# A change to a kernel

A Trainium2 kernel in raw Bass. Each change is traced through the code before it is run; then its result is given, and at the end why.

## The inputs

From the reference program:

~~~python
D_MODEL = 1024
BATCH = 1
SEQ = 512
DEPTH = 1
HEAD_DIM = 64
GRID_W = 64
NA_HEADS = 8
NA_KH = 8
NA_KW = 16
DIL_CONFIGS = ((128, 1), (512, 4), (2048, 16))
DIL_HEADS_PER_GROUP = 4
DIL_HEADS = DIL_HEADS_PER_GROUP * len(DIL_CONFIGS)
DIL_QBLOCK = 64
ROT_DIM = HEAD_DIM // 4
ROPE_THETA = 500000.0
D_FF = -(-8 * D_MODEL // (3 * 256)) * 256
EPS = 1e-6
NEG_INF = -1e30
WA = NA_HEADS * HEAD_DIM
WB = DIL_HEADS * HEAD_DIM
WB_OUT = DIL_HEADS_PER_GROUP * HEAD_DIM
W_IN = 3 * WA + 3 * WB + 2 * D_MODEL
f32 = jnp.float32
DEPTH_2 = 2
CTX_LEN = 256
N_MIXERS = 2
NORM_EPS = 1e-6
ATTN_HEADS = 16
ATTN_KV_HEADS = 4
HEAD_DIM_2 = D_MODEL // ATTN_HEADS
ATTN_GROUP = ATTN_HEADS // ATTN_KV_HEADS
Q_WIDTH = ATTN_HEADS * HEAD_DIM_2
KV_WIDTH = ATTN_KV_HEADS * HEAD_DIM_2
QKV_WIDTH = Q_WIDTH + 2 * KV_WIDTH
AXIS_DIM = HEAD_DIM_2 // 2
ROPE_THETA_2 = 10000.0
Q_BLOCK = 128
HGRN_WIDTH = D_MODEL
HGRN_EXPAND = 128
HGRN_HEADS = HGRN_WIDTH // HGRN_EXPAND
HGRN_DK = HGRN_EXPAND
def setup_inputs(seed=0):
    out = dict(first_inputs(seed))
    for name, value in second_inputs(seed + 1).items():
        if name != "x":
            out[name + "_2"] = value
    return out
def setup_inputs(seed=0):
    import zlib
    import numpy as np
    out = dict(_drawn_inputs(seed))
    spreads = {}
    factors = {'b_ada': 3.108,
     'g_norm1': 8.0,
     'g_norm2': 3.509,
     'b_gate': 8.0,
     'g_qa': 8.0,
     'g_ka': 8.0,
     'g_qb': 8.0,
     'g_kb': 8.0,
     'rpb': 8.0,
     'ctx_2': 4.189,
     'norm_mix_w_2': 3.746,
     'norm_ffn_w_2': 2.685,
     'attn_q_norm_2': 8.0,
     'attn_k_norm_2': 8.0,
     'hgrn_out_norm_2': 24.217}
    for name, (base, spread) in spreads.items():
        noise = np.random.default_rng([zlib.crc32(name.encode()), seed]).standard_normal(out[name].shape)
        drawn = base * np.exp(spread * noise) if base else spread * noise
        out[name] = __import__('jax').numpy.asarray(drawn.astype(out[name].dtype))
    for name, factor in factors.items():
        out[name] = (out[name] * factor).astype(out[name].dtype)
    return out
~~~

## The kernel

This version passes the check below. Parts that the changes do not touch are left out, as marked.

~~~python
from collections import namedtuple
from contextlib import ExitStack
import numpy as np
import concourse.bass as bass
from concourse import mybir
F32 = mybir.dt.float32
F32R = mybir.dt.float32r
BF16 = mybir.dt.bfloat16
U8 = mybir.dt.uint8
ALU = mybir.AluOpType
ACT = mybir.ActivationFunctionType
AX = mybir.AxisListType
NT = 512
# ... lines 14 to 20 left out
USZ = 1024
# ... lines 22 to 103 left out
class Ring:
# ... lines 105 to 107 left out
    def peek(self):
        return self.cells[self.n % len(self.cells)]
# ... lines 110 to 151 left out
GSum = namedtuple("GSum", "s1 s2 hi lo t_in t_add t_free t_hi t_lo")
# ... lines 153 to 179 left out
class Waiter:
    def __init__(self, eng, sems):
        self.eng, self.sems, self.seen = eng, sems, {}
    def wait_ge(self, *toks):
        most = {}
        for name, v in flat(toks):
            most[name] = max(most.get(name, 0), v)
        for name, v in most.items():
            if v > self.seen.get(name, 0):
                self.seen[name] = v
                self.eng.wait_ge(self.sems[name], v)
def build_program(nc, t_in, out):
# ... lines 192 to 195 left out
    def tick(name, n=1):
        count[name] = count.get(name, 0) + n
# ... lines 198 to 210 left out
    def place(name, shape, dt, at):
        return nc.alloc_sbuf_tensor_at(name, shape, dt, offset=at)
# ... lines 213 to 216 left out
    XL, _ = fixed("XL", 8 * NT)
    XC, XC_at = fixed("XC", 8 * NC)
    HLh, _ = fixed("HLh", 8 * NT, F32R)
    HLl, _ = fixed("HLl", 8 * NT, F32R)
# ... lines 221 to 226 left out
    CONST, _ = fixed("CONST", 640)
    COL, _ = fixed("COL", NCOLS)
    MOD1, _ = fixed("MOD1", 48)
    MOD2, _ = fixed("MOD2", 96)
    MOD3, _ = fixed("MOD3", 96)
    COEF, _ = fixed("COEF", 48)
    SMALL, _ = fixed("SMALL", 16)
    ROPE, _ = fixed("ROPE", 1024)
    LBS, _ = fixed("LBS", 40)
    AR = base[0]
# ... lines 237 to 263 left out
    def getunit(src, rows, cols):
        u = Unit()
        u.key = (src, rows, cols)
# ... lines 267 to 269 left out
        shape = lambda t: t[:, 0:u.sz].rearrange("p (k n) -> p k n", k=u.nk)
        u.buf = RAW[u.k % NRAW][:, 0:u.sz]
        u.w, u.hi, u.lo = shape(RAW[u.k % NRAW]), shape(SHI[u.k % NSPL]), shape(SLO[u.k % NSPL])
# ... lines 273 to 282 left out
    def getada(src, m, cell):
        u = Unit()
        u.key, u.nk, u.n = (src, m), 1, USZ
# ... lines 286 to 293 left out
    def with_splits(steps):
        at, p = [], 0
        for u in units:
            if u.k < NSPL:
                p = first_splits[u.k]
            if u.k >= NSPL:
                p = max(p, units[u.k - NSPL].rel_at, first_splits[min(u.k, 6)])
                if u.key[0] == "w_in":
                    p = max(p, min(units[u.k - NSPL].rel_at + 1, u.first_at))
            assert p <= u.first_at, (u.key, p, u.first_at)
# ... lines 304 to 307 left out
        at.sort(key=lambda q: q[0])
        done, n = [], 0
        for i, st in enumerate(steps):
            while n < len(at) and at[n][0] <= i:
                done.append(at[n][1])
                n += 1
            done.append(st)
        return done
    def load_order():
# ... lines 317 to 320 left out
        return sorted([(u.at, u) for u in adas + units] + own[1:], key=lambda p: p[0])
# ... lines 322 to 334 left out
    emitted = set()
    def after(key):
        while key not in emitted:
            yield "wait"
    def note(key):
        emitted.add(key)
        return
        yield
    def weave(*pairs):
        left = [[g, w, 0.0, False] for g, w in pairs]
        now = 0.0
        while left:
            known = len(emitted)
            for p in sorted(left, key=lambda q: q[2]):
# ... lines 349 to 357 left out
                break
            else:
                assert len(emitted) > known, "every sequence waits for another"
    def run(gen):
        for _ in gen:
            pass
    def main_with(bg, main, every):
        for i, _ in enumerate(main, 1):
# ... lines 366 to 378 left out
        for _ in range(n):
# ... lines 380 to 465 left out
        for s, _ in sq.apart:
# ... lines 467 to 482 left out
    def proj(u, c0, parts):
        toks = []
        for o, h, rdy, t_free in parts:
            for k in range(0, u.nk, 2):
# ... lines 487 to 489 left out
                work[0] += 3 * sum(h[j][0].shape[1] for j in range(k, min(k + 2, u.nk)))
# ... lines 491 to 530 left out
    def pipelined(jobs):
        tail = iter(())
        for job in jobs:
            while True:
                try:
                    got = next(job)
                except StopIteration as end:
                    new = end.value or iter(())
                    break
# ... lines 540 to 552 left out
    def headnorm(sq, bank, src, t_mm, T, gain, W, dst, t_dfree, views=None):
# ... lines 554 to 566 left out
    def roped(n, t_n, T, perm, W, dst, t_dfree, t_rope, dview=None, xview=None):
# ... lines 568 to 604 left out
    def attention(items, W, finish):
        st, exps, dgs = {}, {}, {}
        def s1(pair):
            mms, t_q, used = [], [], []
            for it in pair:
                mm, t = it["scores"]()
                work[0] += 2 * sum(at.stop - at.start for at, _, _ in mm)
                mms.append(mm)
                t_q += t
                used.append((it["e"](), W["m"].next(), scores.next()))
            n = pair[0]["n"]
            masks, t_mask = zip(*(it.get("mask", (None, None)) for it in pair))
            t_mm, t_max, t_exp = tick("p_score", 2), tick("v_max", 2), tick("a_exp", 2)
            put(Score(mms, [ps.ap[:, 0:n] for _, _, ps in used], [e.ap[:, 0:n] for e, _, _ in used],
                      [m.ap for _, m, _ in used], masks, t_q, [ps.free for _, _, ps in used], t_mm,
                      [e.free for e, _, _ in used], [m.free for _, m, _ in used], t_mask, t_max, t_exp))
            for h, (it, (e, m, ps)) in enumerate(zip(pair, used)):
                one = lambda t: (t[0], t[1] - 1 + h)
                ps.free = [one(t_max) if masks[h] else one(t_exp)]
                if "masked" in it:
                    it["masked"](one(t_max))
                st[id(it)] = (e, one(t_exp))
                exps[id(it)] = (m, one(t_exp))
                it["scored_by"](t_mm)
        def s2(pair):
            es, t_es = zip(*(st[id(it)] for it in pair))
            nk = pair[0]["n"] // 128
            wide = W["pt"].peek().ap.shape[1] >= 2 * pair[0]["n"]
            cells = [W["pt"].next()] * 2 if wide else [W["pt"].next(), W["pt"].next()]
            at = (0, nk) if wide else (0, 0)
            blocks = [(h, j) for h in range(2) for j in range(nk)]
            step = 4 if wide else 3
            toks = [[], []]
            for n0 in range(0, 2 * nk, step):
                part = blocks[n0:n0 + step]
                hs = sorted({h for h, _ in part})
                b = take()
                flip[0] ^= 1
                on = "a" if flip[0] else "v"
                work[0] += 256 * len(part)
                t_mm, t2 = tick("p_flip"), tick(on + "_flip")
                p, (h0, j0) = cells[hs[0]], part[0]
                dst = p.ap[:, 128 * (at[h0] + j0):128 * (at[h0] + j0 + len(part))]
                put(Flip([es[h].ap[:, 128 * j:128 * j + 128] for h, j in part], b.ap, dst, on, [t_es[h] for h in hs],
                         b.free, t_mm, p.free, t2))
                give(b, t2)
                for h in hs:
                    toks[h].append(t2)
                    es[h].free = [t_mm]
                yield
            for h, it in enumerate(pair):
                st[id(it)] = (cells[h], at[h], toks[h])
        def shares(it):
            m, t_exp = exps.pop(id(it))
            d = W["dg"].next()
            t_rec, t = tick("v_rec"), tick("a_share")
            put(Share(m.ap, d.ap, t_exp, t_rec, d.free, t))
            m.free = [t]
            d.rdy = [t]
            dgs[id(it)] = d
        def s3(pair):
            ps, at, toks = zip(*(st.pop(id(it)) for it in pair))
            ds = [dgs.pop(id(it)) for it in pair]
            nk = pair[0]["n"] // 128
            b = take()
            vals = [[it["values"](j) for j in range(nk)] for it in pair]
            work[0] += 512 * nk + 512
            t_mm = tick("p_pv")
            put(Pv([p.ap[:, 128 * a:128 * (a + nk)] for p, a in zip(ps, at)], nk, b.ap, [[v for v, _ in vs] for vs in vals], [d.ap for d in ds], list(toks),
                   vals[0][0][1], [d.rdy for d in ds], b.free, t_mm))
            for c in (*ps, *ds):
                c.free = [t_mm]
            return b, t_mm
        def normed(b, t_mm):
            o = W["o"].next()
            t_rb, t = tick("a_rb"), tick("v_onorm")
            put(OutNorm(b.ap, o.ap, t_mm, o.free, t_rb, t))
            give(b, t)
            return o, t
        pairs = [items[i:i + 2] for i in range(0, len(items), 2)]
        n = len(pairs)
# ... lines 686 to 698 stand in the diff
            if read:
# ... lines 700 to 712 stand in the diff
        o.free = [t1, t2]
        return [t1, t2]
    def gates(layer, part, ctxv=0):
        return lambda m: (mod(layer, part, m, ctxv), mtok(layer, 8 * part + m))
    def halves(W):
        out = {}
        for name in "rf":
            cells = [Cell(c.ap[:, a:a + 256], c.free) for c in W[name].cells for a in range(0, c.ap.shape[1] - 255, 256)]
            out[name] = Ring([])
            out[name].cells = cells
        return out
    ready = {}
    def projected(src, cols, srcs):
        if (src, cols) in ready:
            for _ in range(6):
                yield
            return ready.pop((src, cols))
        u = getunit(src, ktiles(0, 8), cols)
        bs = [take() for _ in srcs]
        toks = yield from proj(u, 0, [(b.ap[:, 0:T], hh, rdy, b.free) for b, (c0, T, hh, rdy) in zip(bs, srcs)])
        release(u, toks[-1])
        return bs, toks
    def sums(us, wide, hid, part, gate, st, last):
        for m in range(8):
            u, c = us[128 * m // wide], 128 * m % wide
            b = take()
            terms = [(u.hi[:, k, c:c + 128], u.lo[:, k, c:c + 128], hid[k].hi[:, part.c0:part.c0 + part.T],
                      hid[k].lo[:, part.c0:part.c0 + part.T], hid[k].rdy) for k in range(u.nk)]
            work[0] += 3 * part.T * u.nk
            t = tick("p_mm")
            put(Chunk(b.ap[:, 0:part.T], terms, True, True, [u.tok] + b.free, t))
            gc, t_g = gate(m)
            t2 = tick("v_res")
            put(Resid(part.x[m], b.ap[:, 0:part.T], gc, part.T, t, t_g, part.x_rdy[m], t2))
            part.x_rdy[m] = [t2]
            give(b, t2)
            if last and c + 128 == wide:
                release(u, t)
            square(st, m, part.x[m], [t2])
            yield
        if last:
            for h in hid:
                h.free = [t]
    def normed_part(part, st, cf, t_cf, shift, W, hfree, scaled=None):
        W = {"f": scaled or W["f"]}
        rs = rstd(st)
        yield
        late = None
        for k in range(9):
            if k < 8:
                now = norm_tile(k, part.x, part.x_rdy, part.T, rs, cf[k], t_cf, *shift(k), W, part.h, hfree)
            if late:
                norm_low(*late, W, part.h, part.h_rdy, hfree)
            late = now
            yield
    def turnover(us, wide, hid, accs, others, norm_of, keys, wait):
        side, starts, now = [], [], 0
        st = accs[-1][2]
        st.late, st.split = [st.f.cells.pop() for _ in range(3)], 5
        held, scaled = [], None
        if keys:
            room = 8 - sum(1 + ctx for _, _, ctx in keys)
            for _, _, st in accs[max(0, len(accs) - room):]:
                held.append(take())
                st.bank = Cell(held[-1].ap[:, 0:st.T], held[-1].free)
            if room - len(held) > 1:
                spare = [take() for _ in range(room - len(held))]
                scaled = Ring([])
                scaled.cells = [Cell(b.ap[:, 0:256], b.free) for b in spare]
                held += spare
        def beside():
            while side:
                if next(side[0], "end") != "end":
                    return
                side.pop(0)
                starts.pop(0)
        for n, (part, gate, st) in enumerate(accs):
            for _ in sums(us, wide, hid, part, gate, st, n == len(accs) - 1):
                if starts and now >= starts[0]:
                    beside()
# ... lines 793 to 800 left out
        done = {}
        for part in parts:
            for group in (tiles[0:2], tiles[2:3]):
                for k in range(8):
                    while side and not part.h_rdy[k]:
                        beside()
                    for u, bl, bc in group:
# ... lines 808 to 815 left out
                        if t:
                            done[(u.k, part.c0 >= NT)] = t
# ... lines 818 to 822 left out
        for b in held:
            give(b, all_now())
        for (src, cols, ctx), (u, bl, bc) in zip(keys, tiles):
            ready[(src, cols)] = ([bl, bc], [done[(u.k, False)], done[(u.k, True)]]) if ctx else ([bl], [done[(u.k, False)]])
# ... lines 827 to 837 left out
    def marked(items, needs, name):
        items[0]["needs"] = needs
        items[-1]["scored"] = name + " scored"
        items[-1]["done"] = name + " done"
# ... lines 842 to 866 left out
    W = arena({"va": (1, 4 * 512, F32, 4), "qa": (4, 512, F32, 4), "vb": (1, 3 * 4 * 256, F32, 4),
               "qb": (6, 512, F32, 4), "mk": (1, 1536, F32, 4), "bi": (5, 384, F32, 4), "e": (4, 384, F32, 4),
               "f": (4, 512, F32, 4), "pt": (3, 768, F32, 4), "r": (2, 512, F32, 4), "o": (2, 128, F32, 4), "dg": (2, 128, F32, 4),
# ... lines 870 to 881 left out
    early = slots([Cell(place(f"early{i}", [128, USZ], F32, AR + 4 * USZ * i)[:, :]) for i in range(12)])
    for i, c in enumerate(ada_cells + early):
        c.at = 6.5 + 0.01 * i
    loads = {m: ada_load(0, m, c) for m, c in zip(first, [None] * 2 + early)}
    st = Stats(NT, W)
    st.bank = Cell(PS[:, 1024:1536])
    st.late, st.split = [*W["pt"].cells, *W["f"].cells], 1
# ... lines 889 to 977 left out
    def na_qk(j, which):
# ... lines 979 to 984 left out
        def tail():
# ... lines 986 to 991 left out
            emitted.add(f"{which} {j}")
# ... lines 993 to 1050 left out
    def dl_qk(j, g, which):
# ... lines 1052 to 1056 left out
        def tail():
# ... lines 1058 to 1065 left out
            emitted.add(f"dilated {which} {g} {j}")
# ... lines 1067 to 1135 left out
    for j in range(4):
        dense += [after(f"na {j - 2} scored")] if j > 1 else []
# ... lines 1138 to 1145 left out
    dense += [after("na 3 done"), qb2_cells()]
# ... lines 1147 to 1155 left out
    def merge(W, hid):
        for p in range(4):
# ... lines 1158 to 1188 left out
            for q in range(2):
                (s1, t1), (s2, t2) = sgs[(q, 0)], sgs[(q, 8)]
                h = hs[q]
                t3, t4, t5 = tick("v_gsum"), tick("a_ghi"), tick("v_glo")
                put(GSum(s1.ap, s2.ap, h.hi, h.lo, [t1, t2], t3, h.free, t4, t5))
                s2.free = [t3]
                s1.free = [t4, t5]
# ... lines 1196 to 1201 left out
    def ffn(W, hid, li, srcs, accs):
        done = 0
# ... lines 1204 to 1211 left out
        for i in range(FT):
# ... lines 1213 to 1235 left out
            if i in groups[done] and i == groups[done][-1] and done < 5:
                pend.append(done)
                done += 1
# ... lines 1239 to 1244 left out
    W = arena({"hh": (6, 512, F32R, 4), "hl": (6, 512, F32R, 4), "f": (4, 512, F32, 4), "r": (2, 512, F32, 4)}, blk, c_at)
# ... lines 1246 to 1278 left out
        for i, _ in enumerate(main):
# ... lines 1280 to 1297 left out
    W = arena({"f": (4, 512, F32, 4), "r": (2, 512, F32, 4), "hh": (2, TT, F32R, 4), "hl": (2, TT, F32R, 4),
               "q": (2, TT, F32, 4), "k": (2, TT, F32, 4), "v": (1, 6 * 256, F32, 4), "e": (4, TT, F32, 4),
               "pt": (2, 2 * TT, F32, 4), "o": (2, 128, F32, 4), "dg": (2, 128, F32, 4), "m": (8, 8, F32, 4)}, blk, c_at)
    hid = hids(W)
    cat = [(0, NT, hl, hl_rdy), (NT, NC, hc, hc_rdy)]
    def qk2(cell, cols, g, name):
        if ("qkv", cols) in ready:
            (b1, b2), (t1, t2) = ready.pop(("qkv", cols))
            yield
            s1 = squared(b1.ap, t1, NT, W)
        else:
# ... lines 1309 to 1311 left out
            s1 = squared(b1.ap, t1, NT, W)
# ... lines 1313 to 1317 left out
        emitted.add(name + " projected")
        def tail():
            yield
            n = W["f"].next()
            t5 = headnorm(s1, b1, b1.ap, t1, NT, g, W, n.ap, n.free)
# ... lines 1323 to 1329 left out
            emitted.add(name)
# ... lines 1331 to 1375 left out
        for _ in range(n):
# ... lines 1377 to 1385 left out
    for i in range(8):
        if i < 7:
            dense += [after(f"att {i - 1} scored")] if i > 0 else []
            dense += [qtile(i + 1)]
        if 0 < i < 7:
            dense += [after(f"att {i - 1} done"), out2(i - 1, hid[(i - 1) % 2]), note(f"out2 {i - 1}")]
# ... lines 1392 to 1410 left out
    W = arena({"hh": (6, TT, F32R, 4), "hl": (6, TT, F32R, 4), "f": (4, TT, F32, 4), "r": (2, 512, F32, 4)}, all_now(), c_at)
    hid = hids(W)
    def with_mask(main):
        for i, _ in enumerate(main):
# ... lines 1415 to 1424 left out
    W = arena({"v": (1, 6 * 256, F32, 4), "xy": (4, 2 * TT, F32, 4), "kk": (2, TT, F32, 4), "q": (2, NT, F32, 4),
               "sg": (2, NT, F32, 4), "t": (2, TT + 1, F32, 4), "ek": (1, TT + 1, F32, 4), "eq": (1, NT, F32, 4),
               "R": (1, 2 * NT, F32, 4), "A": (1, NT, F32, 4), "kt": (1, TT + 1, F32, 4), "S": (4, 128, F32, 4),
               "f": (1, NT, F32, 4), "r": (1, NT, F32, 4), "hh": (2, NT, F32R, 4), "hl": (2, NT, F32R, 4),
               "pe": (4, 8, F32, 4), "de": (4, 8, F32, 4)}, blk)
# ... lines 1430 to 1439 left out
    def hgate(h, d):
        if h > 1:
            yield from after(f"levels {h - 2}")
        bs, toks = yield from projected("hin", seg(2048 + 1024 * d + 128 * h, 128), cat)
        if h > 0:
            yield from after(f"diag {h - 1}")
# ... lines 1446 to 1448 left out
        for b, t, (c0, T, _, _) in zip(bs, toks, cat):
# ... lines 1450 to 1455 left out
        def tail():
# ... lines 1457 to 1471 left out
            emitted.add(f"gate {h} {d}")
# ... lines 1473 to 1475 left out
    def hq(h):
        if h > 1:
            yield from after(f"levels {h - 2}")
# ... lines 1479 to 1485 left out
        emitted.add(f"q {h} of the mixer")
        yield
    def hg(h):
        if h > 1:
            yield from after(f"head {h - 2}")
# ... lines 1491 to 1499 left out
        emitted.add(f"g {h} of the mixer")
        yield
    def hscan(h, O):
# ... lines 1503 to 1531 left out
        def read(d, n, S, eq, t_eq):
# ... lines 1533 to 1546 left out
        for d in range(2):
            _, _, pend, dec, t_pd = H[(h, d)]
            S = []
            for n, i in enumerate(order[d]):
# ... lines 1551 to 1561 left out
                if n > 2:
                    read(d, n - 3, S[n - 2], eq, t_eq)
# ... lines 1564 to 1566 left out
            read(d, 2, S[3], eq, t_eq)
# ... lines 1568 to 1570 left out
            t = read(d, 3, S[4], eq, t_eq)
# ... lines 1572 to 1576 left out
    def hlevels(h, At, a_tok):
        q = H[("q", h)]
        cells = [H[(h, d)][0] for d in range(2)]
        done = {}
        def left(lv):
# ... lines 1582 to 1598 left out
            done[lv] = (R, t_exp, t_q, on)
        def upper(lv):
            R, t_exp, t_q, on = done[lv]
            if on == "v":
                put(LevB(R.ap[:, NT:2 * NT], q.ap, [t_exp, q.rdy], t_q))
        def right(lv):
            R, t_exp, t_q, on = done[lv]
# ... lines 1606 to 1623 left out
    def hhead(h):
        if h == 6:
            heads_pace[0] = 0.75
        yield from after(f"gate {h} 0")
        yield from after(f"gate {h} 1")
        yield from after(f"q {h} of the mixer")
# ... lines 1630 to 1638 left out
        emitted.add(f"diag {h}")
        yield
        yield
        if h == 0:
            yield from after("g 0 of the mixer")
# ... lines 1644 to 1657 left out
        yield from after(f"v {h // 2} of the mixer")
# ... lines 1659 to 1670 left out
        emitted.add(f"levels {h}")
        def tail():
# ... lines 1673 to 1690 left out
            yield from after(f"g {h} of the mixer")
            if 1 < h < 6:
                yield from after(f"out of heads {h // 2 * 2 - 2}")
            sg, hs = H[("g", h)], heads_out[h]
            if h > 5:
                yield from after("gate 7 1")
# ... lines 1697 to 1707 left out
            emitted.add(f"head {h}")
            yield
        return tail()
    def hwo(h0, stats=()):
        yield from after(f"head {h0 + 1}")
        yield from accum(lambda c0: ([getunit("hwo", ktiles(h0, 2), seg(c0, 512))], 512),
                         heads_out[h0:h0 + 2], [lat_part(gates(2, 2, 0))], stats)
        emitted.add(f"out of heads {h0}")
    def hwo6():
        yield from after("head 6")
        yield from accum(lambda c0: ([getunit("hwo", ktiles(6, 1), seg(0, 1024))], 1024), heads_out[6:7],
                         [lat_part(gates(2, 2, 0))])
    def hv(p):
        c = vcell[p % 2]
        if p > 1:
            yield from after(f"head {2 * p - 3}")
# ... lines 1724 to 1726 left out
        emitted.add(f"v {p} of the mixer")
# ... lines 1728 to 1747 left out
    W = arena({"hh": (6, NT, F32R, 4), "hl": (6, NT, F32R, 4), "f": (4, NT, F32, 4), "r": (2, 512, F32, 4)}, all_now())
# ... lines 1749 to 1763 left out
    with ExitStack() as ctx:
        S = {}
# ... lines 1766 to 1783 left out
        def _(eng):
# ... lines 1785 to 1843 left out
            def gsum(st):
                a.wait_ge(st.t_add, st.t_free)
                eng.activation(st.hi, st.s1, ACT.Copy).then_inc(S["a_ghi"], 1)
# ... lines 1847 to 1925 left out
        def _(eng):
# ... lines 1927 to 1936 left out
            def square_(st):
                if st.on == "g":
                    g.wait_ge(st.t_acc)
                    eng.tensor_tensor(st.acc, st.acc, st.out, ALU.add).then_inc(S["g_sqadd"], 1)
            def hrope(st):
# ... lines 1942 to 1948 left out
                eng.tensor_tensor(d, x, r, ALU.add).then_inc(S["g_rope"], 1)
# ... lines 1950 to 1952 left out
            def gate_x(st):
                g.wait_ge(st.t_y[0:2])
                g.wait_ge(st.t_free)
                eng.tensor_tensor(st.y, st.x, st.lnk, ALU.add if st.back else ALU.subtract).then_inc(S["g_y"], 1)
            def diag_k(st):
                g.wait_ge(st.t_in, st.t_free)
                eng.tensor_tensor(st.out, st.a, st.b, ALU.add).then_inc(S["g_diag"], 1)
# ... lines 1960 to 1973 left out
        def _(eng):
# ... lines 1975 to 1989 left out
            def norm_b(st):
                v.wait_ge(st.t_hi, st.t_nf, st.t_hfree)
                eng.scalar_tensor_tensor(out=st.lo, in0=st.x, scalar=st.bias, in1=st.hi.bitcast(F32), op0=ALU.add,
                                         op1=ALU.subtract).then_inc(S["v_nlo"], 1)
            def ada_(st):
# ... lines 1995 to 1997 left out
                for j, c in enumerate(st.cs):
                    if j < n - 1:
                        v.wait_ge(st.t_dfree)
                    eng.tensor_tensor_reduce(w if j == n - 1 else st.dump, c, w, 1.0, st.bias, ALU.mult, ALU.add,
                                             st.mod[:, j:j + 1]).then_inc(S["v_ada"], 1)
            def coef_(st):
                v.wait_ge(st.t_mod)
                eng.scalar_tensor_tensor(out=st.out, in0=st.scale, scalar=1.0, in1=st.gain, op0=ALU.add,
# ... lines 2006 to 2021 left out
            def score(st):
                for h in range(2):
                    v.wait_ge((st.t_mm[0], st.t_mm[1] - 1 + h), st.t_mfree[h])
                    low = st.m[h][:, 1:2]
                    if st.mask[h] is not None:
                        v.wait_ge(st.t_mask[h], st.t_efree[h])
                        eng.tensor_tensor_reduce(st.e[h], st.ps[h], st.mask[h], -1.0, 3e38, ALU.add, ALU.min,
# ... lines 2029 to 2044 left out
            def gsum(st):
                v.wait_ge(st.t_in)
                eng.tensor_tensor(st.s1, st.s1, st.s2, ALU.add).then_inc(S["v_gsum"], 1)
                v.wait_ge(st.t_hi, st.t_add, st.t_free)
                eng.tensor_tensor(st.lo, st.s1, st.hi.bitcast(F32), ALU.subtract).then_inc(S["v_glo"], 1)
            def resid(st):
                v.wait_ge(st.t_mm, st.t_gate, st.t_x)
                eng.scalar_tensor_tensor(out=st.x, in0=st.src, scalar=st.gate, in1=st.x, op0=ALU.mult,
                                         op1=ALU.add).then_inc(S["v_res"], 1)
# ... lines 2054 to 2064 left out
            def lowerb(st):
# ... lines 2066 to 2071 left out
                eng.tensor_tensor(LB[:, 3, :], LB[:, 1, :], LB[:, 2, :], ALU.add).then_inc(S["v_lb"], 1)
# ... lines 2073 to 2078 left out
                eng.tensor_tensor(LB[:, 2, :], LB[:, 1, :], LB[:, 2, :], ALU.add).then_inc(S["v_lb"], 1)
# ... lines 2080 to 2082 left out
                eng.tensor_scalar(LB[:, 4, :], LB[:, 0, :], -1.0, 1.0, ALU.mult, ALU.add).then_inc(S["v_lb"], 1)
# ... lines 2084 to 2086 left out
            def gate_f(st):
                v.wait_ge(st.t_in)
                eng.tensor_scalar(st.a, st.a, st.omc, st.lbc, ALU.mult, ALU.add).then_inc(S["v_f"], 1)
                v.wait_ge(st.t_f, st.t_kfree)
                eng.tensor_scalar(st.kk, st.a, -1.0, 1.0, ALU.mult, ALU.add).then_inc(S["v_kk"], 1)
            def gate_x(st):
                v.wait_ge(st.t_in, st.t_free)
                first = st.g[:, 0:TT]
                if st.back:
                    eng.tensor_tensor_scan(st.x, first, RS, 0.0, ALU.add, ALU.mult).then_inc(S["v_scan"], 1)
                    v.wait_ge(st.t_scan, st.t_pfree, st.t_dfree)
                    eng.tensor_tensor(st.pend[:, 0:6], st.x[:, 127:TT:128], st.g[:, 128:TT + 1:128],
                                      ALU.add).then_inc(S["v_pend"], 1)
                else:
                    eng.tensor_tensor_scan(st.x, RS, first, 0.0, ALU.mult, ALU.add).then_inc(S["v_scan"], 1)
                    v.wait_ge(st.t_scan, st.t_pfree, st.t_dfree)
                    eng.tensor_copy(st.pend[:, 0:6], st.x[:, 127:TT:128]).then_inc(S["v_pend"], 1)
            def scan_s(st):
# ... lines 2105 to 2107 left out
                else:
                    eng.scalar_tensor_tensor(out=st.s2, in0=st.s, scalar=st.dec, in1=st.bank, op0=ALU.mult,
                                             op1=ALU.add).then_inc(S["v_state"], 1)
# ... lines 2111 to 2264 left out
def pack_weights(x, units):
    w = np.empty(sum(128 * u.sz for u in units), np.float32)
    for u in units:
        name, layer = SOURCES[u.key[0]]
        m = x[name][layer]
        if len(u.key) == 2:
            w[u.off:u.off + 128 * u.sz] = m[:, 128 * u.key[1]:128 * u.key[1] + 128].T.reshape(-1)
            continue
        _, rows, cols = u.key
# ... lines 2274 to 2308 left out
~~~

## The check

Each version is built for the chip and then run in the instruction-level simulator with its race detector on. The run must end, and the outputs must be finite and agree with the reference within bounds. A version can fail by a data race, a semaphore race, a deadlock, NaN or inf, wrong values, a read of memory that it has not written, or a refusal by the build. The simulator fills memory that was never written with NaN and refuses most reads of bytes that still belong to an earlier tile.

## Change 1, to the kernel above

~~~diff
--- before.py
+++ after.py
@@ -686,13 +686,20 @@
         for i in range(n + 4):
             turn, read = 0 <= i - 2 < n, 0 <= i - 3 < n
             turns = s2(pairs[i - 2]) if turn else iter(())
-            for _ in turns:
-                yield
-                break
-            if read:
+            yield from turns
+            needs = pairs[i][0].get("needs", ()) if i < n else ()
+            early = read and any(key not in emitted for key in needs)
+            if early:
                 done = normed(*s3(pairs[i - 3]))
                 yield
-            yield from turns
+            for key in needs:
+                yield from after(key)
+            if read and not early:
+                done = normed(*s3(pairs[i - 3]))
+            if i < n:
+                s1(pairs[i])
+                if "scored" in pairs[i][1]:
+                    emitted.add(pairs[i][1]["scored"])
             if turn:
                 for it in pairs[i - 2]:
                     shares(it)
@@ -700,13 +707,7 @@
                 finish(pairs[i - 3][0], *done)
                 if "done" in pairs[i - 3][1]:
                     emitted.add(pairs[i - 3][1]["done"])
-            if i < n:
-                for key in pairs[i][0].get("needs", ()):
-                    yield from after(key)
-                s1(pairs[i])
-                if "scored" in pairs[i][1]:
-                    emitted.add(pairs[i][1]["scored"])
-                yield
+            yield
     def out_split(o, t_o, src, hi, lo, t_free):
         t1, t2 = tick("a_ohi"), tick("g_olo")
         put(OutSplit(src, hi, lo, t_o, t_free, t1, t2))
~~~

### Trace

1. The diff has two hunks, both inside the trip loop of `attention`.
   - Hunk 1: the one-step `for _ in turns: yield; break` becomes `yield from turns`, so all `Flip` blocks of `pairs[i-2]` come first. This touches `pt`, `e` and the banks from `take()`.
   - Hunk 1: `needs` and `early` are computed. If a key is unmet, `normed(*s3(pairs[i-3]))` runs before the waiting, otherwise after it. This touches `pt`, `dg`, `o` and one bank.
   - Hunk 1: `s1(pairs[i])` and the "scored" key move ahead of `shares(pairs[i-2])`. This touches `e`, `m`, `scores` and `dg`.
   - Hunk 2: the old needs/`s1` block after `finish` is removed, and the trip's last `yield` becomes unconditional.

2. Control flow: is `done` always bound when `finish(pairs[i-3][0], *done)` runs? `early` contains `read`. The two cases are `early` and `read and not early`, and together they are exactly `read`. `early` is stored before any waiting, so keys emitted during the wait cannot run `s3` twice. For trips 0 to 2 `read` is false and `finish` is skipped. For i = n to n+3, `needs` is `()`, so `early` is false and `s3` runs for n-3 to n-1 in trips n to n+2. Trip n+3 does nothing but yield. Every pair gets `s1`, `s2`, `shares` and `s3` once.

3. Dictionary order per pair: `s1` in trip i fills `st` and `exps`. `s2` in trip i+2 replaces `st[id(it)]` with `(cells[h], at[h], toks[h])`, and `shares` in trip i+2 pops `exps` and fills `dgs`. `s3` in trip i+3 pops both. `s2` is now fully drained before `s3`, and they work on different pairs. No pop comes before its fill.

4. Could `s1(i)` take an `e` cell with a stale `free`? The ring holds 4 in both arenas, and a trip takes 2. Trip 0 takes cells 0,1, trip 1 takes 2,3, trip 2 takes 0,1 again. In trip 2, `s2(pairs[0])` is drained first and sets `es[h].free = [t_mm]` at its last block. `s1(pairs[2])` then passes `[e.free for e, _, _ in used]`, and `score` waits with `v.wait_ge(st.t_mask[h], st.t_efree[h])` on the masked path. Trip 10 repeats this with pair 8, and the last `s1` in trip n-1 follows pair n-3. The Flip precedes the new Score in emission, as before.

5. Could `s1(i)` take an `m` cell before `shares` has recorded its reader? This is the one order really inverted. `m.free = [t]` is set in `shares(pairs[i-2])`, now after `s1(pairs[i])`. A ring of 4 would hand pair i the cells of pair i-2 with an old token, a race. The second arena prints `"m": (8, 8, F32, 4)`. Pair 4 takes the cells of pair 0, whose `shares` ran in trip 2, and pair 10 takes those of pair 6, shared in trip 8. That closes with a distance of four trips. The first arena's `m` entry lies in lines 870 to 881, left out. Six cells would be enough (pair i-3, shared in trip i-1); four would not. This remains open for the first arena only.

6. `dg` has 2 cells. `shares(i-2)` takes both, and these were last filled for pair i-3. Their reader is Pv in `s3(i-3)`, which sets `c.free = [t_mm]`. In both branches `s3(i-3)` stands ahead of `shares(pairs[i-2])` in the trip. In trip 3, `s3(0)` records its token, then `shares(1)` takes the cells with that token in `d.free`. Closed by the placement of `if read and not early`.

7. `pt`: what changes when all of `s2(i-2)` precedes `s3(i-3)`? In the first arena there are 3 cells of 768 with `e` 384 wide, so n is at most 384, `wide` is true and one cell goes per pair. In the second, two cells of 2*TT serve pairs of n at most TT, also wide. With two cells, pair i-2 takes that of pair i-4, whose Pv was emitted in trip i-1 with `c.free = [t_mm]`. Pair i-3 sits in the other cell, so its probabilities are not overwritten before Pv. `p.free` goes into each Flip.

8. `o` has 2 cells, one per trip, released by `OutSplit` through `o.free = [t1, t2]`. In the early branch an `o` cell stays pending across the needs wait. No second `normed` can run before this trip's `finish`, since the generator is suspended, so the next `o.next()` sees the other cell and the one after sees a recorded release. Banks: Flip does `take` and `give(b, t2)` without a yield between, and `s3` plus `normed` likewise. The attention generator therefore holds no bank from `take()` while it waits.

9. Build-time deadlock: "done" of pair i-3 was emitted before the needs of pair i and is now emitted after them. Can a need of pair i depend on it? That takes a first pair standing exactly 3 after some group's last pair, because nearer distances would have stuck earlier too. In the second layer 512 latent and 256 context queries in blocks of 128, two heads per tile, suggest 6 pairs per group. Then att 0 is pairs 0 to 5, scored in trip 5, done in trip 8. att 1 needs in trip 6, att 2 in trip 12, att 3 in trip 18. `qtile(2)` follows only "att 0 scored"; `out2(0)` and `qtile(3)` follow "att 0 done", available in trip 8. Last pairs are 5 mod 6 and first pairs 0 mod 6, so distance 3 does not occur.

10. The neighbourhood layer, with 4 pairs per group: na 3 ends at pair 15 and is done in trip 18. `dense += [after("na 3 done"), qb2_cells()]` holds back later dilated tiles. Dilated starts fall in trips 16 and 20. The 16 start could not depend on this key even before the change, and trip 20 is after 18. The item lists and their `needs` are left out, so the block count is inferred.

11. Engine queues: does any record wait on a tick of a later record? Score waits on q tokens, Flip of i-2, shares of i-4 and score-bank releases, all emitted earlier. Share waits on `t_exp` of pair i-2, from two trips back. Pv waits on Flip of pair i-3 (trip i-1), `d.rdy` (trip i-1) and values. Ticks are taken beside each `put`, so counter order equals record order on each stream. No wait was removed with the old block; its `after` calls are kept. The score banks depend on the previous Score's `t_exp` or `t_max`, unaffected by Share.

12. "scored" is still emitted after `s1` has called `it["scored_by"](t_mm)`, so a reused q or k cell sees its token. "done" still follows `finish`. The `hid` cells written by `finish` are written no earlier relative to the needs than before.

13. Could altered interleaving trip `assert p <= u.first_at`? The units printed in these layers are requested by the dense side, whose own order is unchanged; only the spacing to attention steps moves. `first_splits` and parts of `with_splits` and `weave` are left out, so a small chance of a builder assertion remains.

14. Weighing: no certain fault was found. The riskiest new access is the Score write into an `m` cell ahead of the Share of pair i-2, closed in the second arena by `"m": (8, 8, F32, 4)` and unseen in the first. Next come a needs/done cycle at distance 3, which four or six pairs per group excludes, and a unit-placement assertion. The expectation is a software-pipeline reordering that keeps every token, and so passes.

Verdict before the run: it passes the check (chance of passing: 85 in 100).

### Result

The version failed with a data race.

~~~text
RaceCondition: Single-core race (core 0)
READ(pt_29_106) without proper synchronization with prior op WRITE(pt_29_106) which is Activation instruction #228, but this READ is only synchronized with Activation instructions through #227.
Prior Instruction I-1877 : ACT Activation wait:S[s_p_flip]>=31 out=[dt.float32@pt_29_106_set:[[768, 128], [1, 384]]] in=[dt.float32@PS_set+3584:[[4096, 128], [1, 384]], 0, 1, 0] func=ActivationFunctionType.Copy  update:S[s_a_flip]++1
Current Instruction I-14152 :  PE Matmult wait:S[s_d24]>=16 out=[dt.float32@PS_set+3072:[[4096, 64], [1, 128]]] in=[dt.float32@pt_29_106_set:[[768, 128], [1, 128]], dt.float32@vb_7_84_set:[[3072, 128], [1, 64]]] start_tensor_calc=True stop_tensor_calc=False tile_size=(128, 64) tile_position=(0, 0) 
~~~

## Trying a fix

The PE Matmult reads `pt_29_106` with `vb`, so it is a `Pv` matmul. It knows Activation only through #227, while ACT #228, a flip copy, wrote those bytes. That copy is 384 columns, three blocks. A wide pair makes parts of four or two, so this is the other path, with `step` 3 and two `pt` cells per pair. Step 7 supposed every pair wide. If three cells rotate (likely), pair i-2 takes a cell of pair i-3 for its second head. `yield from turns` now emits that flip before `s3(pairs[i - 3])` records `c.free = [t_mm]`, so it gets an old `p.free`. A repair must put that Pv between the first flip and the rest. Both branches of `early` come too late, so both go; `s1` can stay ahead of `shares`.

~~~diff
--- before.py
+++ after.py
@@ -687,14 +687,13 @@
             turn, read = 0 <= i - 2 < n, 0 <= i - 3 < n
             turns = s2(pairs[i - 2]) if turn else iter(())
-            yield from turns
-            needs = pairs[i][0].get("needs", ()) if i < n else ()
-            early = read and any(key not in emitted for key in needs)
-            if early:
+            for _ in turns:
+                yield
+                break
+            if read:
                 done = normed(*s3(pairs[i - 3]))
                 yield
-            for key in needs:
+            yield from turns
+            for key in pairs[i][0].get("needs", ()) if i < n else ():
                 yield from after(key)
-            if read and not early:
-                done = normed(*s3(pairs[i - 3]))
             if i < n:
                 s1(pairs[i])
~~~

Flip, Pv, and remaining flips again stand in the order that passed, so each reused `pt` cell carries its last Pv token. `s1` still precedes `shares` and `finish`. The simulator stopped at the first race, so a second fault may show: an `m` ring in the first arena too short for a `Score` before the `Share` of pair i-2. The build already accepted the later "done" keys. The unseen ring is likely as long as the second arena's eight, so a pass is expected. Chance of passing: 86 in 100.

The patched version passed the check.

The run confirms that Pv between the first Flip and the rest removes the race; no chip ran it. It does not prove the cell count, which the try called likely though the arena prints three, or the guessed length of `m`. The try's "must put that Pv between the first flip and the rest" is too strict: for this fault it is enough that `s3` records Pv's token before the first Flip of head 1 is put. The patch cures the fault and keeps `s1` ahead of `shares`. It gives up `early` and the change's later place for Pv, also for wide pairs, which do not need this order. No other printed place needs mending.

## Why change 1 failed

A cell's `free` is read when its next writer is put, so the last reader must have recorded its token by then. `s2` passes `p.free` into each Flip, and `s3` records `c.free = [t_mm]`. A wide pair takes one of the three cells, so draining it early is harmless. A non-wide pair takes two, and when the previous pair took two as well, its second head reaches that pair's first cell.

With the printed width of 768 columns, n = 768 fits a non-wide pair: six blocks per head, in two Flips of three. Before the change, the one-step `for _ in turns` let out only head 0's first Flip ahead of `s3`. That Flip writes the free third cell, and head 1's Flips then found Pv's token.

A chip would be harmed too: by the overview page of the Trainium skill, engines run in parallel and are ordered only by semaphores, so Pv may read another pair's probabilities.

The trace in hindsight. The forecast was wrong. Step 7 went wrong: "`e` 384 wide, so n is at most 384, `wide` is true and one cell goes per pair". The score cell comes from `it["e"]()`, a callable chosen by the item, so the width of the `e` ring does not bound n. The same assumption leaves step 4's ring count for `e` unproven for such items.

The printed `cells = ... if wide else [W["pt"].next(), W["pt"].next()]` should have been run with three cells: pair 0 takes 0 and 1, and pair 1 takes 2 and 0.

Step 11 tested only whether waits point forward, not whether the overwriting Flip had a wait on Pv. Step 5's "This is the one order really inverted" is false too: the later Flips of pair i-2 were also moved ahead of `s3(pairs[i-3])`. Step 14 therefore ranked the wrong access as riskiest, and its "keeps every token" is false: head 1's Flips no longer received Pv's token. The patched version still puts `s1` before `shares` and passed, so the run showed no fault in that order.

To carry over. When a change puts the writer of a ring's cell ahead of another item's reader, as by draining a generator early, run the ring for every branch of its cell allocation, and check that each reused cell's reader has recorded its token before the writer reads `free`.
